# A change to a kernel

A Trainium2 kernel in raw Bass. Each change is traced through the code before it is run; then its result is given, and at the end why.

## The inputs

From the reference program:

~~~python
D_MODEL = 1024
BATCH = 1
SEQ = 1024
DEPTH = 2
N_MIXERS = 2
ROPE_THETA = 500000.0
NORM_EPS = 1e-6
Q_BLOCK = 128
MLA_HEADS = 16
MLA_Q_LORA = 384
MLA_KV_LORA = 256
MLA_NOPE = 64
MLA_ROPE = 32
MLA_V = 64
MLA_QK = MLA_NOPE + MLA_ROPE
MLA_DOWN = MLA_Q_LORA + MLA_KV_LORA + MLA_ROPE
DIFF_HEADS = 8
DIFF_HEAD_DIM = 64
DIFF_V = 2 * DIFF_HEAD_DIM
DIFF_ROPE = DIFF_HEAD_DIM // 4
DIFF_QK_WIDTH = DIFF_HEADS * 2 * DIFF_HEAD_DIM
DIFF_V_WIDTH = DIFF_HEADS * DIFF_V
DIFF_QKV = 2 * DIFF_QK_WIDTH + DIFF_V_WIDTH
D_FF = 2816
CONV_WIDTH = 3
N_MLA_LAYERS = (DEPTH + N_MIXERS - 1) // N_MIXERS
N_DIFF_LAYERS = DEPTH // N_MIXERS
kernel_name = 'hybrid_mla_diffattn_convffn_encoder'
_drawn_inputs = setup_inputs
def setup_inputs(seed: int = 0) -> dict:
    key = jax.random.key(seed)
    ks = jax.random.split(key, 24)
    f32 = jnp.float32
    def dense(k, lead, fan_in, fan_out):
        return jax.random.normal(k, lead + (fan_in, fan_out), f32) * fan_in ** -0.5
    def gain(k, shape):
        return 1.0 + 0.02 * jax.random.normal(k, shape, f32)
    na, nb = (N_MLA_LAYERS,), (N_DIFF_LAYERS,)
    return {
        'x': jax.random.normal(ks[0], (BATCH, SEQ, D_MODEL), f32),
        'positions': jnp.broadcast_to(jnp.arange(SEQ, dtype=jnp.int32), (BATCH, SEQ)),
        'attn_norm_g': gain(ks[1], (DEPTH, D_MODEL)),
        'ffn_norm_g': gain(ks[2], (DEPTH, D_MODEL)),
        'final_norm_g': gain(ks[3], (D_MODEL,)),
        'mla_w_down': dense(ks[4], na, D_MODEL, MLA_DOWN),
        'mla_q_norm_g': gain(ks[5], na + (MLA_Q_LORA,)),
        'mla_kv_norm_g': gain(ks[6], na + (MLA_KV_LORA,)),
        'mla_w_uq': dense(ks[7], na, MLA_Q_LORA, MLA_HEADS * MLA_QK),
        'mla_w_ukv': dense(ks[8], na, MLA_KV_LORA, MLA_HEADS * (MLA_NOPE + MLA_V)),
        'mla_w_o': dense(ks[9], na, MLA_HEADS * MLA_V, D_MODEL),
        'diff_w_qkv': dense(ks[10], nb, D_MODEL, DIFF_QKV),
        'diff_lam_q1': 0.1 * jax.random.normal(ks[11], nb + (DIFF_HEAD_DIM,), f32),
        'diff_lam_k1': 0.1 * jax.random.normal(ks[12], nb + (DIFF_HEAD_DIM,), f32),
        'diff_lam_q2': 0.1 * jax.random.normal(ks[13], nb + (DIFF_HEAD_DIM,), f32),
        'diff_lam_k2': 0.1 * jax.random.normal(ks[14], nb + (DIFF_HEAD_DIM,), f32),
        'diff_w_o': dense(ks[15], nb, DIFF_V_WIDTH, D_MODEL),
        'ffn_w_up': dense(ks[16], (DEPTH,), D_MODEL, 2 * D_FF),
        'ffn_conv_w': jax.random.normal(ks[17], (DEPTH, CONV_WIDTH, 2 * D_FF), f32) * CONV_WIDTH ** -0.5,
        'ffn_conv_b': 0.02 * jax.random.normal(ks[18], (DEPTH, 2 * D_FF), f32),
        'ffn_w_down': dense(ks[19], (DEPTH,), D_FF, D_MODEL),
    }
def setup_inputs(seed=0):
    import zlib
    import numpy as np
    out = dict(_drawn_inputs(seed))
    spreads = {}
    factors = {'final_norm_g': 26.928,
     'mla_q_norm_g': 8.0,
     'mla_kv_norm_g': 8.0,
     'diff_lam_k2': 146.992,
     'ffn_norm_g': 8.0,
     'diff_lam_q1': 14.074,
     'diff_lam_k1': 38.126,
     'diff_lam_q2': 25.392,
     'ffn_conv_b': 8.0,
     'diff_w_qkv': 3.197,
     'diff_w_o': 3.214}
    for name, (base, spread) in spreads.items():
        noise = np.random.default_rng([zlib.crc32(name.encode()), seed]).standard_normal(out[name].shape)
        drawn = base * np.exp(spread * noise) if base else spread * noise
        out[name] = __import__('jax').numpy.asarray(drawn.astype(out[name].dtype))
    for name, factor in factors.items():
        out[name] = (out[name] * factor).astype(out[name].dtype)
    return out
~~~

## The kernel

This version passes the check below. Parts that the changes do not touch are left out, as marked.

~~~python
import math
from contextlib import ExitStack
import numpy as np
import concourse.bass as bass
from concourse import mybir
F32 = mybir.dt.float32
F32R = mybir.dt.float32r
I32 = mybir.dt.int32
ACT = mybir.ActivationFunctionType
ALU = mybir.AluOpType
AX_X = mybir.AxisListType.X
P = 128
D_MODEL = 1024
SEQ = 1024
HALF = 512
KT = D_MODEL // P
QT = SEQ // P
NORM_EPS = 1e-6
ROPE_THETA = 500000.0
MLA_HEADS, MLA_NOPE, MLA_ROPE, MLA_V = 16, 64, 32, 64
MLA_QK = MLA_NOPE + MLA_ROPE
MLA_Q_LORA, MLA_KV_LORA = 384, 256
CQ, CKV = MLA_Q_LORA // P, MLA_KV_LORA // P
MLA_UNITS = CQ + CKV + 1
MLA_SCALE = MLA_QK ** -0.5
DIFF_HEADS, DIFF_DIM = 8, 64
# ... lines 27 to 39 left out
V_COLS = V_CONV_B + 2 * 2 * FT
KB = 1024
HX_AT = 28928
# ... lines 43 to 48 left out
PARTS_AT = LOCAL_LO_AT + 6 * KB
CONV_AT = PARTS_AT + 6 * KB
# ... lines 51 to 54 left out
LATENT_FACTOR_AT = LATENT_AT + 20 * KB
# ... lines 56 to 61 left out
C_COLS = C_ROPE + 4
# ... lines 63 to 71 left out
def need(eng, sem, count):
    if isinstance(count, int) and count <= 0:
        return
    eng.wait_ge(sem, count)
def flat(ap):
    return ap.rearrange("p a n -> p (a n)")
def by_half(buf, first=0):
    return lambda k, half: buf[:, first + k, half * HALF:(half + 1) * HALF]
class Norm:
    def __init__(self, sem, tag, n, width, stat, per_tile=False):
        self.n, self.width, self.stat, self.per_tile = n, width, stat, per_tile
        self.steps = [(k, h) for k in range(n) for h in range(2)] if per_tile else \
# ... lines 84 to 90 left out
    def sum_in(self, x, sq, acc, psum_sum, x_ready=None, sq_total=None):
        self.x, self.sq, self.acc, self.psum_sum, self.x_ready = x, sq, acc, psum_sum, x_ready
        self.sq_total = self.n if sq_total is None else sq_total
    def scale_in(self, x, gain, hi, lo, scaled, psum_rstd, x_ready=None):
        self.x, self.gain, self.hi, self.lo = x, gain, hi, lo
# ... lines 96 to 117 left out
def norm_act(act, nm, between=None):
    for i, (k, half) in enumerate(nm.steps):
# ... lines 120 to 142 left out
    cols = slice(half * HALF, (half + 1) * HALF)
# ... lines 144 to 146 left out
    last = k - len(nm.scaled)
# ... lines 148 to 155 left out
    for k, half in nm.steps:
# ... lines 157 to 162 left out
def norm_pool(pool, nm, between=None):
    for i, (k, half) in enumerate(nm.steps):
# ... lines 165 to 168 left out
def norm_sum(pe, nm, ones, added=None):
    pe.wait_ge(nm.sq_added, nm.n if added is None else added)
    for t in range(QT):
        mm = pe.matmul(nm.psum_sum[:, t:t + 1], nm.acc[:, t * P:(t + 1) * P], ones[:, 0:1],
                       start=(t == 0), stop=(t == QT - 1), skip_group_check=True)
    mm.then_inc(nm.sq_summed, 1)
def norm_sum_halves(pe, nm, ones, others, left):
    last = nm.sq[(nm.n - 1) % len(nm.sq)]
    parts = ((nm.acc, 1, nm.sq_added, others), (nm.acc, 0, nm.sq_added, left), (last, 1, nm.sq_ready, None))
    for i, (squares, half, ready, count) in enumerate(parts):
# ... lines 179 to 197 left out
        self.nm, self.x, self.hh, self.hl, self.gain = nm, x, hh, hl, gain
# ... lines 199 to 202 left out
        self.total = space[:, 0, :]
# ... lines 204 to 230 left out
    def __init__(self, sem, tag, space, used=None, count=lambda n: n, total=0):
        self.raw, self.hi, self.lo = space
        self.total = total
        self.loaded, self.hi_done, self.lo_done = sem(tag + "_loaded"), sem(tag + "_hi_done"), sem(tag + "_lo_done")
        self.used, self.count = used or sem(tag + "_used"), count
def weight_space(sb, tag, tiles=KT):
    return [sb(tag + part, [P, tiles, P], dt) for part, dt in (("_raw", F32), ("_hi", F32R), ("_lo", F32R))]
class Ahead:
    def __init__(self, slots, sources):
        self.slots, self.sources = slots, sources
    def load(self, sp, old):
        for w, last, source in zip(self.slots, old, self.sources):
            if last:
                sp.wait_ge(last.hi_done, last.total)
                sp.wait_ge(last.lo_done, last.total)
            sp.dma_start(w.raw[:], source).then_inc(w.loaded, 16)
    def split_high(self, act, old):
        act.wait_ge(old[0].used, old[0].count(old[0].total))
        for w in self.slots:
            split_high(act, w, 0)
    def split_low(self, pool):
        for w in self.slots:
            split_low(pool, w, 0)
# ... lines 254 to 257 left out
def split_high(act, w, n, used=None):
    act.wait_ge(w.loaded, 16 * (n + 1))
    if not (isinstance(n, int) and n == 0):
        act.wait_ge(w.used, w.count(n) if used is None else used)
    act.activation(w.hi[:], w.raw[:], ACT.Copy).then_inc(w.hi_done, 1)
def split_low(pool, w, n):
    pool.wait_ge(w.hi_done, n + 1)
    pool.tensor_tensor(w.lo[:], w.raw[:], w.hi[:].bitcast(F32), ALU.subtract).then_inc(w.lo_done, 1)
def wait_weight(pe, w, n):
    pe.wait_ge(w.hi_done, n + 1)
    pe.wait_ge(w.lo_done, n + 1)
def three_passes(pe, out, w_hi, w_lo, x_hi, x_lo, start, stop):
    pe.matmul(out, w_hi, x_hi, start=start, stop=False)
    pe.matmul(out, w_hi, x_lo, start=False, stop=False)
    return pe.matmul(out, w_lo, x_hi, start=False, stop=stop)
# ... lines 273 to 277 left out
        self.steps = 0
# ... lines 279 to 301 left out
def rope_pool(pool, r, latent_table, diff_tables):
    for value, table in ((1.0, latent_table[:]), (1.0, diff_tables[0]), (0.0, diff_tables[1])):
        pool.memset(table, value).then_inc(r.filled, 1)
def rope_sines(act, r, cst, tables, which):
    sign = cst[:, C_ROPE + 3:C_ROPE + 4]
    for i in which:
        table, to, rows = tables[i]
        act.activation(table[to, :], r.ang[rows, :], ACT.Sin, scale=sign[rows, :]).then_inc(r.table_done, 1)
def rope_tables(latent_table, diff_tables):
    parts = [(latent_table, slice(64, P), slice(64, P))]
# ... lines 312 to 317 stand in the diff
        def sb(name, shape, dt):
            return c.enter_context(nc.sbuf_tensor(tag + name, shape, dt))
        def sem(name):
            return nc.alloc_semaphore(name=tag + name)
        o_raw = sb("o_raw", [P, KT, SEQ], F32) if outputs is None else outputs
        x_loaded, x_spilled = sem("x_loaded"), sem("x_spilled")
        o_loaded = [sem(f"o_loaded{k}") for k in range(KT)] if outputs is None else None
        o_hi, o_lo = sem("o_hi"), sem("o_lo")
        out_added = sem("out_added")
        warm = nc.alloc_sbuf_tensor_at(tag + "warm", [P, 1], F32, offset=WARM_AT if outputs is None else THIRD_RAW_AT - 4 * KB)
        acc = [c.enter_context(nc.psum_tensor(f"{tag}acc{s}", [P, SEQ], F32)) for s in range(2)]
        sq = [sb(f"sq{i}", [P, SEQ], F32) for i in range(2)]
        sq_acc = sb("sq_acc", [P, SEQ], F32)
        third_at = (THIRD_RAW_AT, THIRD_HI_AT) if outputs is None else (THIRD_RAW_AT, X_OUT_AT + 20 * KB)
        third = [nc.alloc_sbuf_tensor_at(tag + "third" + part, [P, KT, P], dt, offset=at) for part, dt, at in
                 (("_raw", F32, third_at[0]), ("_hi", F32R, third_at[1]), ("_lo", F32R, third_at[1] + 4 * KB))]
        slots = slots + [WeightSlot(sem, "third", third)]
        left_ready = sem("left_ready")
        total = c.enter_context(nc.psum_tensor(tag + "total", [P, SEQ], F32))
# ... lines 337 to 342 stand in the diff
            rstd = c.enter_context(nc.psum_tensor(tag + "rstd", [P, SEQ], F32))
            nm.scale_in(lambda k: o_raw[:, k, :], lambda k: 1.0 - LAM_INIT,
                        by_half(hh), by_half(hl), [q[:] for q in scaled],
                        [rstd[:], total[:]], x_ready=lambda e, k: e.wait_ge(o_loaded[k], 16))
        block = c.enter_context(nc.Block())
        @block.sync
        def _(sp):
            if outputs is None:
                for k in range(KT):
                    sp.dma_start(o_raw[:, k, :], attn_dram[k]).then_inc(o_loaded[k], 16)
# ... lines 353 to 366 left out
        def _(act):
# ... lines 368 to 377 stand in the diff
                act.activation(sq[m % 2][:], out_norm.x(m), ACT.Square).then_inc(out_norm.sq_ready, 1)
            def split(m):
                split_high(act, slots[m % 3], m // 3)
# ... lines 381 to 396 left out
        def _(pool):
# ... lines 398 to 402 left out
            ahead.split_low(pool)
        @block.vector
        def _(dve):
# ... lines 406 to 417 stand in the diff
                dve.tensor_tensor(x[:, m, :], x[:, m, :], acc[m % 2][:], ALU.add).then_inc(out_added, 1)
            def add_last(half):
# ... lines 420 to 422 left out
                else:
                    dve.wait_ge(slots[(KT - 1) % 3].used, (KT - 1) // 3 + 1)
                xm = x[:, KT - 1, cols]
                dve.tensor_tensor(xm, xm, acc[1][:, cols], ALU.add).then_inc(out_added, 1)
# ... lines 427 to 444 left out
        def _(pe):
            ident = cst[:, C_IDENT:C_IDENT + P]
            if normed:
                norm_spread(pe, nm, ident)
            def column(m, half, k):
                w, cols = slots[m % 3], slice(half * HALF, (half + 1) * HALF)
                return three_passes(pe, acc[m % 2][:, cols], w.hi[:, k, :], w.lo[:, k, :], hh[:, k, cols], hl[:, k, cols],
                                    k == 0, k == KT - 1)
# ... lines 453 to 464 stand in the diff
                        column(s, half, k)
                for k, half in steps[-2:]:
                    parts_ready(k, half)
                for s in range(2):
                    for k, half in steps[-2:]:
                        mm = column(s, half, k)
                    mm.then_inc(slots[s].used, 1)
# ... lines 472 to 486 left out
        self.hi_done, self.lo_done, self.total, self.used, self.count = hi_done, lo_done, total, used, count
# ... lines 488 to 510 left out
        def sem(name):
            return nc.alloc_semaphore(name=f"up{layer}_{name}")
# ... lines 513 to 517 left out
        value = [at("value_hi", [P, KT, P], F32R, PARTS_AT), at("value_lo", [P, KT, P], F32R, CONV_AT + 4 * KB)]
        first, second = slice(0, 4), slice(4, 8)
        self.hi, self.lo = [{"A11": spaces[0][i][:, first, :], "A12": spaces[0][i][:, second, :],
                             "S3": spaces[1][i][:, first, :], "A22": spaces[1][i][:, second, :],
                             "S1": local[:, 0], "S2": local[:, 1], "S4": local[:, 2]}
                            for i, local in ((1, local_hi), (2, local_lo))]
# ... lines 524 to 527 left out
        first, second = slice(0, 4), slice(4, 8)
        gate, value = self.raw[par]
# ... lines 530 to 548 left out
class UpAhead:
    def __init__(self, blocks, up_dram):
        self.blocks, self.up_dram = blocks, up_dram
    def load(self, sp, old):
        for s in range(2):
            sp.wait_ge(old[s].hi_done, old[s].total)
            sp.wait_ge(old[s].lo_done, old[s].total)
            sp.dma_start(self.blocks.raw[0][s], self.up_dram[s]).then_inc(self.blocks.plain[s].loaded, 16)
        for s in range(2):
            sp.dma_start(self.blocks.raw[1][s], self.up_dram[2 + s]).then_inc(self.blocks.raw_loaded[1], 16)
    def split_high(self, act, old):
        split_high(act, self.blocks.plain[1], 0)
        act.wait_ge(self.blocks.summed, 3)
        for name in ("S4", "S2", "S1"):
            block_high(act, self.blocks, 1, 1, name)
        act.wait_ge(old[0].used, old[0].count(old[0].total))
        split_high(act, self.blocks.plain[0], 0)
    def split_low(self, pool):
        add_sums(pool, self.blocks, 1, 1, 32)
        split_low(pool, self.blocks.plain[1], 0)
        for name in ("S4", "S2", "S1"):
            block_low(pool, self.blocks, 1, 1, name)
        split_low(pool, self.blocks.plain[0], 0)
def ffn_phase(nc, layer, x, x_out, x_dram, y_dram, up_dram, down_dram, vecs, cst, ones, nm, out_norm, unscaled, blocks, spaces,
              ahead):
    tag = f"ffn{layer}_"
    with ExitStack() as c:
        def at(name, shape, dt, offset):
            return nc.alloc_sbuf_tensor_at(tag + name, shape, dt, offset=offset)
        def sem(name):
            return nc.alloc_semaphore(name=tag + name)
# ... lines 580 to 586 left out
        ps = c.enter_context(nc.psum_tensor(tag + "ps", [P, 8 * HALF], F32))
# ... lines 588 to 590 left out
        BANK_D, BANK_F, BANK_B, BANK_E = range(4, 8)
# ... lines 592 to 594 left out
        value = ps[:, BANK_D * HALF:(BANK_F + 1) * HALF]
# ... lines 596 to 1090 left out
        def sem(name):
            return nc.alloc_semaphore(name=tag + name)
# ... lines 1093 to 1099 left out
        slots = slots + [WeightSlot(sem, "third", third)]
# ... lines 1101 to 1105 left out
        total, spare = psum("total", HALF), psum("spare", HALF)
        rstd = psum("rstd", SEQ)
        total_cols = total[:, 0:QT]
        nm = Norm(sem, "mn", KT, D_MODEL, stat[0])
# ... lines 1110 to 1119 left out
        nm.psum_rstd = [rstd[:]]
# ... lines 1121 to 1310 left out
class ValueWeights:
    def __init__(self, nc, source):
        def sem(name):
            return nc.alloc_semaphore(name="values_" + name)
        self.source = source
        self.hi = nc.alloc_sbuf_tensor_at("values_hi", [P, CKV, MLA_HEADS * MLA_V], F32R, offset=VALUE_HI_AT)
        self.raw = nc.alloc_sbuf_tensor_at("values_raw", [P, CKV, MLA_HEADS * MLA_V], F32, offset=VALUE_LO_AT)
        self.lo = nc.alloc_sbuf_tensor_at("values_lo", [P, CKV, MLA_HEADS * MLA_V], F32R, offset=VALUE_LO_AT)
# ... lines 1319 to 1321 left out
    def split_high(self, act):
        act.wait_ge(self.loaded, 16)
        act.activation(self.hi[:], self.raw[:], ACT.Copy).then_inc(self.hi_done, 1)
    def split_low(self, pool):
        pool.wait_ge(self.hi_done, 1)
        pool.tensor_tensor(self.lo[:], self.raw[:], self.hi[:].bitcast(F32), ALU.subtract).then_inc(self.lo_done, 1)
def mla_attention_phase(nc, lat, table, q_dram, key_dram, cst, outputs, s_ps, factor, nkv, value, wq, wk, proj_ready, ahead):
    tag = "mat_"
    LAG_T, LAG_V = 2, 5
    HT = QT
    Q_PARTS = ({0: (0, 0, 2), 2: (0, 2, 3), 4: (1, 0, 2), 6: (1, 2, 3)}, {0: (0, 0, 3), 2: (1, 0, 3)})
    Q_SLOTS = ((2, 6), (0, 2))
    V_SLOTS, K_SLOTS, ODD_KEY_SLOT, Q_SPLIT, K_SPLIT = (0, 4), (4, 6), 1, 3, 5
    VALUE_UNITS = 2 * QT
    with ExitStack() as c:
        def sb(name, shape, dt):
            return c.enter_context(nc.sbuf_tensor(tag + name, shape, dt))
        def sem(name):
            return nc.alloc_semaphore(name=tag + name)
        def psum(name, cols):
            return c.enter_context(nc.psum_tensor(tag + name, [P, cols], F32))
# ... lines 1343 to 1348 left out
        pt_hi = [sb(f"pt_hi{i}", [P, QT, 2 * P], F32R) for i in range(2)]
        pt_lo = [sb(f"pt_lo{i}", [P, QT, 2 * P], F32R) for i in range(2)]
# ... lines 1351 to 1357 left out
        o_ps, proj_ps = psum("o", HALF), psum("proj", HALF)
        scores_ready, max_ready, shift_ready, exp_done, inv_ready, probs_scaled = [
            sem(n) for n in ("scores_ready", "max_ready", "shift_ready", "exp_done", "inv_ready",
                             "probs_scaled")]
        turned, pt_hi_done, pt_lo_done, o_ready, o_part_done, o_added = [
            sem(n) for n in ("turned", "pt_hi_done", "pt_lo_done", "o_ready", "o_part_done",
                             "o_added")]
        proj_taken, proj_act, q_hi_done, q_lo_done, v_zero, passed_on = [
            sem(n) for n in ("proj_taken", "proj_act", "q_hi_done", "q_lo_done", "v_zero",
                             "passed_on")]
        v_hi_done, v_lo_done, odd_key_hi, odd_key_lo = [
            sem(n) for n in ("v_hi_done", "v_lo_done", "odd_key_hi", "odd_key_lo")]
        key_turned, key_summed, key_hi, key_lo = [
# ... lines 1371 to 1376 stand in the diff
            return 3 * h + (2 + half)
        def head_values(h, parity):
            return outputs[:, bass.ds((h - parity) // 2, 1), :].rearrange("p a (k m) -> p (a k) m", m=P) \
# ... lines 1380 to 1407 left out
        def _(act):
# ... lines 1409 to 1427 left out
            def turn_back(n, t, pair):
# ... lines 1429 to 1431 left out
                for half in range(2):
                    act.wait_ge(turned, 2 * n + (half + 1))
                    act.activation(pt[:, 4 * half:4 * half + 4, (t % 2) * P:(t % 2 + 1) * P],
                                   turn_ps[half][:].rearrange("p (k m) -> p k m", m=P),
                                   ACT.Copy).then_inc(pt_hi_done, 1)
            def take_o(p):
                act.wait_ge(o_ready, p + 1)
                act.activation(o_part[0:64, :], o_ps[64:P, 0:2 * P], ACT.Copy).then_inc(o_part_done, 1)
            def head(h, parity, first, last):
# ... lines 1441 to 1456 stand in the diff
                if scores and parity == 0 and t == ODD_KEY_SLOT:
                    take_odd_key(h)
                if scores and parity == 0 and t in V_SLOTS:
                    b = V_SLOTS.index(t)
                    take_v(h + b, b)
                if scores and more and parity == 1 and t in K_SLOTS:
# ... lines 1463 to 1470 stand in the diff
                if t == Q_SPLIT:
                    split_high(act, wq[parity], (h - parity) // 2 + 1, use_q(h, parity, 1) + 1)
                elif parity == 0:
                    split_high(act, wk, h // 2 + 1, use_k(h, 1) + 1)
            def values_out(j):
                act.wait_ge(values_ready, j + 1)
                act.activation(*value_tiles(j), ACT.Copy).then_inc(values_act, 1)
# ... lines 1478 to 1500 left out
        def _(pool):
# ... lines 1502 to 1506 left out
            def head(h, parity, first, last):
                for t in range(HT):
# ... lines 1509 to 1517 left out
                    if not last and t in Q_SLOTS[parity]:
                        low_q(h + 1, 1 - parity, Q_SLOTS[parity].index(t))
                    if parity == 0 and t == ODD_KEY_SLOT:
                        low_odd_key(h)
# ... lines 1522 to 1527 stand in the diff
                        if t == K_SPLIT and parity == 0:
                            split_low(pool, wk, h // 2 + 1)
            def low_odd_key(h):
# ... lines 1531 to 1536 stand in the diff
                                   v[parity][:, :, MLA_V:2 * MLA_V].bitcast(F32), ALU.subtract).then_inc(v_lo_done, 1)
            norm_low(pool, nkv, 0, 1, nkv.lo_even)
            low_q(0, 0, 0)
            for b in range(2):
# ... lines 1541 to 1547 stand in the diff
                dve.wait_ge(proj_ready, use_q(h, parity, half) + 1)
                need(dve, q_lo_done, 2 * h + half)
# ... lines 1550 to 1557 left out
            def add_output(h, parity, t):
                p = 4 * h + (t - LAG_V) // 2
                rows = 64 * (parity if t >= LAG_V else 1 - parity)
                q0 = ((t - LAG_V) // 2) % 4 * 2 * P
                tile = pair_of(h, parity) - (t < LAG_V and parity == 0)
                dve.wait_ge(o_part_done, p + 1)
                out = flat(outputs[:, bass.ds(tile, 1), q0:q0 + 2 * P])
                dve.tensor_tensor(out[rows:rows + 64, :], o_ps[0:64, 0:2 * P],
                                  o_part[0:64, :], ALU.add).then_inc(o_added, 1)
            def slot(h, parity, t, n, first, scores, more):
# ... lines 1568 to 1574 left out
                                      ALU.mult).then_inc(shift_ready, 1)
                if not (first and t == 0) and (scores or t == 0):
# ... lines 1577 to 1582 stand in the diff
                    for half in range(2):
                        dve.wait_ge(pt_hi_done, 2 * m + (half + 1))
# ... lines 1585 to 1591 stand in the diff
                    dve.wait_ge(v_lo_done, h + 2)
                    add_output(h, parity, LAG_V)
# ... lines 1594 to 1631 left out
        def _(pe):
            def project(w, content, base, total, half, free, first=0, end=None):
# ... lines 1634 to 1641 left out
                if end == total:
                    mm.then_inc(proj_ready, 1)
            def give_q(h, parity, half, first=0, end=CQ):
# ... lines 1645 to 1650 stand in the diff
                    if t == 0:
                        if parity == 0:
# ... lines 1653 to 1661 left out
                    for half in range(2):
                        cols = slice(half * HALF, (half + 1) * HALF)
                        mm = three_passes(pe, s_ps[t % 2][:, cols], q_hi[parity][:, q0:q0 + P],
# ... lines 1665 to 1670 stand in the diff
                    if first and t == LAG_T:
                        pe.wait_ge(values_act, QT)
                        pe.wait_ge(values_dve, QT)
                    for half in range(2):
                        need(pe, pt_lo_done, 2 * m + (half - 1))
                        for k in range(4):
                            key = (4 * half + k) * P
# ... lines 1678 to 1699 stand in the diff
                    give_k(h + 1, K_SLOTS.index(t))
            def head(h, parity, first, last):
                for t in range(HT):
                    slot(h, parity, t, HT * h + t, first, True, not last)
            def value_unit(j):
                key = (j // 2) * P
                cols = slice(HALF * (j % 2), HALF * (j % 2) + HALF)
                if j == 0:
                    pe.wait_ge(value.hi_done, 1)
# ... lines 1709 to 1742 left out
                value_unit(j)
            pairs(pe, head)
            for t in range(LAG_V - 1):
                slot(MLA_HEADS, 0, t, HT * MLA_HEADS + t, False, False, False)
def latent_attention(nc, space, weight_spaces, x_dram, pos_dram, vecs_dram, consts_dram, down_dram, q_dram, key_dram, value_dram, table_dram,
                     vecs, cst, ones, ahead):
    def sem(name):
        return nc.alloc_semaphore(name=name)
    slots = [WeightSlot(sem, f"mdn_w{i}", weight_spaces[i], total=(2, 3)[i]) for i in range(2)]
    proj_ready = sem("mat_proj_ready")
    wq = [WeightSlot(sem, f"mat_wq{b}", [part[:, first:first + CQ, :] for part in weight_spaces[0]], proj_ready,
                     lambda n: 6 * n, total=MLA_HEADS // 2) for b, first in ((0, 0), (1, CQ + CKV))]
    wk = WeightSlot(sem, "mat_wk", [part[:, CQ:CQ + CKV, :] for part in weight_spaces[0]], proj_ready)
    value = ValueWeights(nc, value_dram)
    with ExitStack() as c:
        def sb(name, shape, dt):
            return c.enter_context(nc.sbuf_tensor(name, shape, dt))
        lat = Latent(sb)
        table = sb("lat_table", [P, SEQ], F32)
        stat = nc.alloc_sbuf_tensor_at("lat_stat", [P, QT], F32, offset=LATENT_STAT_AT + 64)
        s_ps = [c.enter_context(nc.psum_tensor(f"lat_s{i}", [P, SEQ], F32)) for i in range(2)]
        nkv = Norm(sem, "kvn", CKV, MLA_KV_LORA, stat)
        with nc.sbuf_tensor("mdn_hh", [P, KT, SEQ], F32R) as hh, nc.sbuf_tensor("mdn_hl", [P, KT, SEQ], F32R) as hl:
            raw = nc.alloc_sbuf_tensor_at("mdn_raw", [P, CQ + CKV, SEQ], F32, offset=LATENT_AT)
            factor = nc.alloc_sbuf_tensor_at("mdn_factor", [P, SEQ], F32, offset=LATENT_FACTOR_AT)
            mla_down_phase(nc, space, hh, hl, down_dram, x_dram, pos_dram, vecs_dram, consts_dram, table_dram, vecs, cst, ones, lat, table,
                           raw, factor, s_ps, nkv, value, slots, Ahead([wq[0], wk, wq[1]], [q_dram[0], key_dram[0], q_dram[1]]))
        mla_attention_phase(nc, lat, table, q_dram, key_dram, cst, space, s_ps, factor, nkv, value, wq, wk,
                            proj_ready, ahead)
def diff_attention_phase(nc, x, hh, hl, w_dram, table_dram, lam_dram, x_dram, attn_dram, vecs, cst, ones, nm, unscaled, pending,
                         o_norm, slots, proj_ready, ahead):
    tag = "dif_"
    LAG_V = 5
    HT = QT
    with ExitStack() as c:
        def sb(name, shape, dt):
            return c.enter_context(nc.sbuf_tensor(tag + name, shape, dt))
        def sem(name):
            return nc.alloc_semaphore(name=tag + name)
        def psum(name, cols):
            return c.enter_context(nc.psum_tensor(tag + name, [P, cols], F32))
        pt = sb("pt", [P, 4, QT, 2 * P], F32R)
        pt_hi, pt_lo = [pt[:, i] for i in (0, 1)], [pt[:, i] for i in (2, 3)]
        wkv, wq = slots
# ... lines 1787 to 1793 left out
        factor = sb("factor", [P, SEQ], F32)
# ... lines 1795 to 1805 left out
        s_ps = [psum(f"s{i}", SEQ) for i in range(2)]
        turn_ps = [psum(f"turn{i}", HALF) for i in range(2)]
        o_ps, proj_ps = psum("o", HALF), psum("proj", HALF)
        (scores_ready, max_ready, exp_done, inv_ready, ratio_ready, eps_ready, mixed) = [
            sem(n) for n in ("scores_ready", "max_ready", "exp_done", "inv_ready", "ratio_ready",
                             "eps_ready", "mixed")]
        (turned, pt_hi_done, pt_lo_done, o_ready, o_taken, o_stored, x_stored) = [
            sem(n) for n in ("turned", "pt_hi_done", "pt_lo_done", "o_ready", "o_taken", "o_stored",
                             "x_stored")]
# ... lines 1815 to 1822 left out
        nm.acc, nm.psum_sum, nm.psum_rstd = unscaled.total, s_ps[1][:, 0:QT], [s_ps[1][:]]
# ... lines 1824 to 2261 left out
            def values(h, parity, t):
                p, b = 4 * h + (t - LAG_V) // 2, ((t - LAG_V) // 2) % 2
                pe.wait_ge(pt_lo_done, 4 * p + 4)
                if t == LAG_V:
                    need(pe, sums_taken, h)
                    pe.wait_ge(proj_taken, bank(h, TURN1) + 1)
                need(pe, o_taken, p)
                for k in range(QT):
                    tile = v_tile(k, parity if t >= LAG_V else 1 - parity)
                    mm = three_passes(pe, o_ps[:, 0:2 * P], v_hi[:, tile, :], v_lo[:, tile, :],
                                      pt_hi[b][:, k, :], pt_lo[b][:, k, :], k == 0, k == QT - 1)
                mm.then_inc(o_ready, 1)
# ... lines 2274 to 2390 left out
def encoder_trunk(nc, x, pos, vecs_in, consts_in, mla_down, mla_q, mla_keys, mla_values, mla_o, up0, down0, diff_qkv,
# ... lines 2392 to 2396 left out
    with ExitStack() as c:
        def sb(name, shape, dt):
            return c.enter_context(nc.sbuf_tensor(name, shape, dt))
        vecs, cst, ones = sb("vecs", [P, V_COLS], F32), sb("cst", [P, C_COLS], F32), sb("ones", [P, 1], F32)
        spaces = [weight_space(sb, f"weights{i}") for i in range(2)]
        def slots(tag, totals, used=None, counts=(lambda n: n, lambda n: n)):
            return [WeightSlot(lambda n: nc.alloc_semaphore(name=n), f"{tag}_w{i}", spaces[i], used, counts[i],
                               totals[i]) for i in range(2)]
        mo = slots("mo", (3, 3))
        heads_scope = ExitStack()
        heads_space = heads_scope.enter_context(nc.sbuf_tensor("heads", [P, KT, SEQ], F32, side="right"))
        with nc.cleanup_on_exit():
            latent_attention(nc, heads_space, spaces, x, pos, vecs_in, consts_in, mla_down, mla_q, mla_keys, mla_values, table_dram,
                             vecs, cst, ones,
                             Ahead(mo, (mla_o[0], mla_o[1])))
        def norm(name, width=D_MODEL, per_tile=False):
            stat = sb(name + "_stat", [P, QT * KT if per_tile else QT], F32)
            return Norm(lambda n: nc.alloc_semaphore(name=n), name, KT, width, stat, per_tile)
        ffn0_norm, diff_norm, ffn1_norm, final_norm = [
# ... lines 2416 to 2418 left out
        up_blocks = [UpBlocks(nc, layer, spaces) for layer in range(2)]
# ... lines 2420 to 2422 left out
        hh, hl = sb("hh", [P, KT, SEQ], F32R), sb("hl", [P, KT, SEQ], F32R)
        def x_in(layer):
            return nc.alloc_sbuf_tensor_at(f"x_in{layer}", [P, KT, SEQ], F32, offset=X_IN_AT)
        xs = x_in(0)
        with nc.cleanup_on_exit():
            project_phase(nc, "mo_", xs, hh, hl, mla_o, cst, ones, None, heads_space, x, x_spill, None, ffn0_norm,
                          mo, UpAhead(up_blocks[0], up0))
        heads_scope.close()
        with nc.sbuf_tensor("x_first", [P, KT, SEQ], F32) as x_first:
            unscaled = Unscaled(diff_norm, lambda n: nc.alloc_semaphore(name=n), x_first, hh, hl,
                                lambda k: vecs[:, V_ATTN_G + KT * DIFF_LAYER + k:V_ATTN_G + KT * DIFF_LAYER + k + 1])
# ... lines 2434 to 2464 left out
    values = ukv[:, :, MLA_NOPE:].reshape(CKV, P, MLA_HEADS * MLA_V).transpose(1, 0, 2)
# ... lines 2466 to 2501 left out
    down, q_heads, key_pairs, values = pack_mla(w["mla_w_down"][0], w["mla_w_uq"][0], w["mla_w_ukv"][0])
# ... lines 2503 to 2523 left out
~~~

## The check

Each version is built for the chip and then run in the instruction-level simulator with its race detector on. The run must end, and the outputs must be finite and agree with the reference within bounds. A version can fail by a data race, a semaphore race, a deadlock, NaN or inf, wrong values, a read of memory that it has not written, or a refusal by the build. The simulator fills memory that was never written with NaN and refuses most reads of bytes that still belong to an earlier tile.

## Change 1, to the kernel above

~~~diff
--- before.py
+++ after.py
@@ -312,6 +312,7 @@
     for rows, table in ((slice(0, 32), diff_tables[0]), (slice(32, 64), diff_tables[1])):
         parts += [(table, slice(q, q + 32), rows) for q in (0, 64)]
     return parts
+EARLY_SPLITS, EARLY_PRODUCTS = 5, 2
 def project_phase(nc, tag, x, hh, hl, w_dram, cst, ones, attn_dram, outputs, x_dram, spill_dram, nm, out_norm, slots,
                   ahead):
     with ExitStack() as c:
@@ -337,6 +338,7 @@
         out_norm.sum_in(lambda k: flat(x[:, bass.ds(k, 1), :]), [q[:] for q in sq], sq_acc[:], total[:, 0:QT],
                         sq_total=KT + 1)
         normed = nm is not None
+        own_splits = [(k, half) for half in range(2) for k in range(KT)][EARLY_SPLITS:]
         if normed:
             scaled = [nc.alloc_sbuf_tensor_at(f"{tag}scaled{i}", [P, SEQ], F32, offset=RAW_AT + 4 * SEQ * i)
                       for i in range(3)]
@@ -368,10 +370,9 @@
             if normed:
                 norm_act(act, nm)
             else:
-                for k in range(KT):
-                    act.activation(hh[:, k, 0:HALF], o_raw[:, k, 0:HALF], ACT.Copy).then_inc(o_hi, 1)
-                for k in range(KT):
-                    act.activation(hh[:, k, HALF:SEQ], o_raw[:, k, HALF:SEQ], ACT.Copy).then_inc(o_hi, 1)
+                for k, half in own_splits:
+                    cols = slice(half * HALF, (half + 1) * HALF)
+                    act.activation(hh[:, k, cols], o_raw[:, k, cols], ACT.Copy).then_inc(o_hi, 1)
             act.activation(warm[:], ones[:, 0:1], ACT.Sqrt)
             def square(m):
                 act.wait_ge(out_added, m + 1)
@@ -406,12 +407,11 @@
             if normed:
                 norm_dve(dve, nm)
             else:
-                for half in range(2):
-                    for k in range(KT):
-                        cols = slice(half * HALF, (half + 1) * HALF)
-                        dve.wait_ge(o_hi, KT * half + k + 1)
-                        dve.tensor_tensor(hl[:, k, cols], o_raw[:, k, cols], hh[:, k, cols].bitcast(F32),
-                                          ALU.subtract).then_inc(o_lo, 1)
+                for i, (k, half) in enumerate(own_splits):
+                    cols = slice(half * HALF, (half + 1) * HALF)
+                    dve.wait_ge(o_hi, i + 1)
+                    dve.tensor_tensor(hl[:, k, cols], o_raw[:, k, cols], hh[:, k, cols].bitcast(F32),
+                                      ALU.subtract).then_inc(o_lo, 1)
             dve.wait_ge(x_loaded, 16)
             def add(m):
                 dve.wait_ge(slots[m % 3].used, m // 3 + 1)
@@ -453,12 +453,12 @@
             def first_units():
                 for s in range(2):
                     wait_weight(pe, slots[s], 0)
-                steps = nm.steps if normed else [(k, half) for half in range(2) for k in range(KT)]
+                steps = nm.steps if normed else [(k, half) for half in range(2) for k in range(KT)][EARLY_PRODUCTS:]
                 def parts_ready(k, half):
                     if normed:
                         norm_wait(pe, nm, k, half)
-                    else:
-                        pe.wait_ge(o_lo, KT * half + k + 1)
+                    elif (k, half) in own_splits:
+                        pe.wait_ge(o_lo, own_splits.index((k, half)) + 1)
                 for k, half in steps[:-2]:
                     parts_ready(k, half)
                     for s in range(2):
@@ -1371,6 +1371,9 @@
             sem(n) for n in ("key_turned", "key_summed", "key_hi", "key_lo")]
         values_ready, values_act, values_dve = [sem(n) for n in ("values_ready", "values_act", "values_dve")]
         value_banks = [turn_ps[0], turn_ps[1], o_ps]
+        early_hh, early_hl = [nc.alloc_sbuf_tensor_at(tag + "early_" + n, [P, KT, SEQ], F32R, offset=at)
+                              for n, at in (("hh", HX_AT), ("hl", HX_AT + 32 * KB))]
+        early_hi, early_lo = sem("early_hi"), sem("early_lo")
         def use_q(h, parity, half):
             return 3 * h + parity + half
         def use_k(h, half):
@@ -1441,16 +1444,24 @@
                 for t in range(HT):
                     n = HT * h + t
                     slot(h, parity, t, n, first, scores=True, more=not last)
+            def early_high(k):
+                act.wait_ge(o_added, 8 * k + 8)
+                act.activation(early_hh[:, k, 0:HALF], outputs[:, k, 0:HALF], ACT.Copy).then_inc(early_hi, 1)
             def slot(h, parity, t, n, first, scores, more):
+                if not scores and t == 1:
+                    take_o(4 * h + (t - LAG_V) // 2)
                 if not (first and t < LAG_T) and (scores or t < LAG_T):
                     turn_back(n - LAG_T, (t - LAG_T) % HT, 4 * h + (t - LAG_T) // 2)
+                if not scores and t == 1:
+                    for k in range(EARLY_PRODUCTS, EARLY_SPLITS):
+                        early_high(k)
                 if scores:
                     col = parity * HT + t
                     act.wait_ge(shift_ready, n + 1)
                     need(act, turned, 2 * n - 6)
                     act.activation(probs[t % 4][:], s_ps[t % 2][:], ACT.Exp, bias=shift[:, col:col + 1],
                                    scale=MLA_SCALE, accum_out=row_sum[:, col:col + 1]).then_inc(exp_done, 1)
-                if t % 2 == 1 and not (first and t < LAG_V):
+                if t % 2 == 1 and not (first and t < LAG_V) and (scores or t != 1):
                     take_o(4 * h + (t - LAG_V) // 2)
                 if scores and more and t in Q_SLOTS[parity]:
                     take_q(h + 1, 1 - parity, Q_SLOTS[parity].index(t))
@@ -1463,8 +1474,12 @@
                     take_k(h + 1, K_SLOTS.index(t))
                 if scores and more and t in (Q_SPLIT, K_SPLIT):
                     split_next(h, parity, t)
-                if scores and not more and t == 7:
-                    ahead.split_high(act, (wq[0],))
+                if scores and not more and t in (1, 2):
+                    if t == 1:
+                        act.wait_ge(wq[0].used, wq[0].count(wq[0].total))
+                    split_high(act, ahead.slots[t - 1], 0)
+                if scores and not more and t in (3, 4):
+                    early_high(t - 3)
             def split_next(h, parity, t):
                 if isinstance(h, int) and h + 2 >= MLA_HEADS:
                     return
@@ -1522,6 +1537,10 @@
                     if parity == 0 and t in V_SLOTS:
                         b = V_SLOTS.index(t)
                         low_v(h + b, b)
+                    if last and t in (2, 3):
+                        split_low(pool, ahead.slots[t - 2], 0)
+                    if last and t in (4, 5):
+                        early_low(t - 4)
                     if not (isinstance(h, int) and h + 2 >= MLA_HEADS):
                         if t == Q_SPLIT:
                             split_low(pool, wq[parity], (h - parity) // 2 + 1)
@@ -1531,6 +1550,10 @@
                 pool.wait_ge(odd_key_hi, h // 2 + 1)
                 pool.tensor_tensor(lat.key_lo[1][0:64, :], k32[0:64, :], lat.key_hi[1][0:64, :].bitcast(F32),
                                    ALU.subtract).then_inc(odd_key_lo, 1)
+            def early_low(k):
+                pool.wait_ge(early_hi, k + 1)
+                pool.tensor_tensor(early_hl[:, k, 0:HALF], outputs[:, k, 0:HALF], early_hh[:, k, 0:HALF].bitcast(F32),
+                                   ALU.subtract).then_inc(early_lo, 1)
             def low_v(h, parity):
                 pool.wait_ge(v_hi_done, h + 1)
                 pool.tensor_tensor(v[parity][:, :, 2 * MLA_V:3 * MLA_V], head_values(h, parity),
@@ -1541,7 +1564,8 @@
                 pool.memset(v[b][:, :, 0:MLA_V].bitcast(F32), 0.0).then_inc(v_zero, 1)
             low_q(0, 0, 1)
             pairs(pool, head)
-            ahead.split_low(pool)
+            for k in range(EARLY_PRODUCTS, EARLY_SPLITS):
+                early_low(k)
         @block.vector
         def _(dve):
             def take_q(h, parity, half):
@@ -1577,6 +1601,8 @@
                     col = (parity * HT + t - 1) % (2 * HT)
                     dve.wait_ge(exp_done, n)
                     dve.reciprocal(inv_sum[:, col:col + 1], row_sum[:, col:col + 1]).then_inc(inv_ready, 1)
+                if not scores and t == 1:
+                    add_output(h, parity, t)
                 if not (first and t < LAG_T) and (scores or t < LAG_T):
                     m, tm = n - LAG_T, (t - LAG_T) % HT
                     b = (tm // 2) % 2
@@ -1585,7 +1611,7 @@
                         part = (slice(None), slice(4 * half, 4 * half + 4), slice((tm % 2) * P, (tm % 2 + 1) * P))
                         dve.tensor_tensor(pt_lo[b][part], turn_ps[half][:].rearrange("p (k m) -> p k m", m=P),
                                           pt_hi[b][part].bitcast(F32), ALU.subtract).then_inc(pt_lo_done, 1)
-                if t % 2 == 1 and not (first and t < LAG_V) and not (parity == 0 and t == LAG_V):
+                if t % 2 == 1 and not (first and t < LAG_V) and not (parity == 0 and t == LAG_V) and (scores or t != 1):
                     add_output(h, parity, t)
                 if parity == 0 and t == LAG_V + 1:
                     dve.wait_ge(v_hi_done, h + 2)
@@ -1645,6 +1671,31 @@
                 project(wq[parity], (h - parity) // 2, 0, CQ, half, use_q(h, parity, half), first, end)
             def give_k(h, half):
                 project(wk, h // 2, CQ, CKV, half, use_k(h, half))
+            def values(h, parity, t, first):
+                p = 4 * h + (t - LAG_V) // 2
+                b = ((t - LAG_V) // 2) % 2
+                pe.wait_ge(pt_lo_done, 4 * p + 4)
+                if t == LAG_V:
+                    pe.wait_ge(v_lo_done, h + 1)
+                if first and t == LAG_V:
+                    pe.wait_ge(v_zero, 2)
+                need(pe, o_added, p)
+                vh = v[parity if t >= LAG_V else 1 - parity]
+                for k in range(QT):
+                    pe.matmul(o_ps[:, 0:2 * P], vh[:, k, MLA_V:3 * MLA_V], pt_hi[b][:, k, :],
+                              start=(k == 0), stop=False)
+                    mm = pe.matmul(o_ps[:, 0:2 * P], vh[:, k, 0:2 * MLA_V], pt_lo[b][:, k, :],
+                                   start=False, stop=(k == QT - 1))
+                mm.then_inc(o_ready, 1)
+            def early_products():
+                for w in ahead.slots:
+                    wait_weight(pe, w, 0)
+                pe.wait_ge(exp_done, HT * MLA_HEADS)
+                for k in range(EARLY_PRODUCTS):
+                    pe.wait_ge(early_lo, k + 1)
+                    for s, w in enumerate(ahead.slots):
+                        three_passes(pe, s_ps[s][:, 0:HALF], w.hi[:, k, :], w.lo[:, k, :], early_hh[:, k, 0:HALF],
+                                     early_hl[:, k, 0:HALF], k == 0, False)
             def slot(h, parity, t, n, first, scores, more):
                 if scores:
                     q0 = t * P
@@ -1665,6 +1716,8 @@
                                           q_lo[parity][:, q0:q0 + P], lat.key_hi[parity][:, cols],
                                           lat.key_lo[parity][:, cols], True, True)
                     mm.then_inc(scores_ready, 1)
+                if not scores and t == 1:
+                    values(h, parity, t, first)
                 if not (first and t < LAG_T) and (scores or t < LAG_T):
                     m, tm = n - LAG_T, (t - LAG_T) % HT
                     pe.wait_ge(probs_scaled, m + 1)
@@ -1678,22 +1731,10 @@
                             mm = pe.transpose(turn_ps[half][:, k * P:(k + 1) * P],
                                               probs[tm % 4][:, key:key + P], cst[:, C_IDENT:C_IDENT + P])
                         mm.then_inc(turned, 1)
-                if t % 2 == 1 and not (first and t < LAG_V):
-                    p = 4 * h + (t - LAG_V) // 2
-                    b = ((t - LAG_V) // 2) % 2
-                    pe.wait_ge(pt_lo_done, 4 * p + 4)
-                    if t == LAG_V:
-                        pe.wait_ge(v_lo_done, h + 1)
-                    if first and t == LAG_V:
-                        pe.wait_ge(v_zero, 2)
-                    need(pe, o_added, p)
-                    vh = v[parity if t >= LAG_V else 1 - parity]
-                    for k in range(QT):
-                        pe.matmul(o_ps[:, 0:2 * P], vh[:, k, MLA_V:3 * MLA_V], pt_hi[b][:, k, :],
-                                  start=(k == 0), stop=False)
-                        mm = pe.matmul(o_ps[:, 0:2 * P], vh[:, k, 0:2 * MLA_V], pt_lo[b][:, k, :],
-                                       start=False, stop=(k == QT - 1))
-                    mm.then_inc(o_ready, 1)
+                if not scores and t == 1:
+                    early_products()
+                if t % 2 == 1 and not (first and t < LAG_V) and (scores or t != 1):
+                    values(h, parity, t, first)
                 if scores and more and t in Q_PARTS[parity]:
                     give_q(h + 1, 1 - parity, *Q_PARTS[parity][t])
                 if scores and more and parity == 1 and t in K_SLOTS:
~~~

### Trace

1. Hunks in order.
- Constants: `EARLY_SPLITS, EARLY_PRODUCTS = 5, 2`.
- `own_splits`: the 16 (k, half) pairs without the first five, 11 entries from (5,0).
- Project ACT and DVE: split only `own_splits` into `hh`/`hl`; `o_hi`, `o_lo` count to 11.
- Project PE: `steps` drops (0,0), (1,0); waits on `o_lo` only for own pairs; banks of `acc[0]`, `acc[1]`.
- Attention: `early_hh` at `HX_AT`, `early_hl` 32 KB above; semaphores `early_hi`, `early_lo`.
- ACT: `early_high`; tail t=1 `take_o` moved first; `split_high` of `ahead.slots` moved to t=1,2 of the last head.
- Pool: `split_low` at t=2,3, `early_low` at t=4,5 and after the loop.
- DVE: tail t=1 `add_output` moved first.
- PE: `values` factored out; `early_products` writes `s_ps[s][:, 0:HALF]`; tail t=1 reordered.

2. Project counts. Own order is (5,0), (6,0), (7,0), (0,1) to (7,1). DVE waits `o_hi >= i + 1`, 1 to 11. PE at (5,0) waits `o_lo >= 1`, at (7,1) `>= 11`, equal to the increments. `steps[-2:]` is still (6,1), (7,1). The normed call keeps `nm.steps`. The counts agree.

3. Accumulation across phases. Does `acc[s][:, 0:HALF]` continue what `early_products` began? The first project matmul on half 0 is now k=2 with `start` = `k == 0` false. `s_ps` are two [P, 1024] fp32 tensors, two banks each, the first PSUM allocations in `latent_attention`; `acc` are the first two in `project_phase`, same shape and order, after `s_ps` is released. The printed order points to banks 0-1 and 2-3 for both. The Trainium skill, PSUM — Partial Sum Buffer, states that the written-bits belong to physical PSUM, are shared by aliasing tensors, and that a first matmul clears only the bank of its output. `early_products` starts at k=0 in banks 0 and 2, setting bits on 512 columns; half 1 starts at (0,1) in banks 1 and 3 and leaves them alone. Attention uses 4 + 2 (`turn_ps`) + 2 banks; later `values` writes go to `o_ps`. The last score write precedes `early_products` in PE order, and that page has matmuls completing in program order. The sum holds given that placement.

4. Aliasing of `early_hh`/`early_hl` with `hh`/`hl`. Pairs (2,0) to (4,0) are read by project PE from `hh[:, k, cols]`, written only under the early names. Each tensor is 8 x 1024 x 4 = 32768 bytes, so `hl` directly after `hh` matches `HX_AT + 32 * KB`. Is `hh` at 28928? Two weight spaces take 2 x 3 x 4096 = 24576 bytes, leaving 4352 for `vecs`, `cst`, `ones` and the stat tiles, among others, whose sizes are left out; the total cannot be formed. `HX_AT` predates the change. The reads follow the end of the attention block. What else occupies bytes 28928 to 94464 in attention (`lat`, `table`, lines 1343 to 1357) is left out.

5. Span written early. `early_hh[:, k, 0:HALF]` covers 28928 + 4096k for 2048 bytes, k up to 4, ending at 47360; `early_hl` covers 61696 to 80128. k=0,1 are written in head 15 at t=3..5, k=2..4 in the tail. Whether those bytes hold a live tile at that time is decided by the `Latent` layout and the allocation list, both left out. The timing fits latents dead after the last projection and keys dead after the last scores, but no printed line fixes it. This stays open.

6. `early_high` waits. `add_output` has p = 4h + (t-5)//2 and makes `o_added` = p + 1. Output tile k holds heads 2k and 2k+1, pairs 8k to 8k+7, so `o_added >= 8 * k + 8` covers the full tile: 8, 16, then 24, 32, 40, all reached long before head 15 (p = 60 onward). Value data kept in `outputs` through `head_values` is overwritten by then. ACT copy to F32R in SBUF and Pool subtract on SBUF operands are legal; Pool touches no PSUM. `early_hi` increments in order k=0..4 from one engine; `early_low(k)` waits k + 1. `early_lo` reaches 1, 2 before `early_products` needs them.

7. Moved `split_high`. ACT at t=1 of head 15 waits `wq[0].used >= 6 * 8 = 48`. Does `proj_ready` reach 48? Each head pair has six uses: `use_q` = 3h + parity + half, `use_k` = 3h + 2 + half. For h=15, parity 1: q uses 46, 47, so the count ends at 48. Q for head 15 is projected in head 14 (`give_q(h + 1, ...)`), before t=1 of head 15. That wait covers every PE read of `weight_spaces[0]` hi and lo by `wq` and `wk`. `mo[0]` = `spaces[0]`, `mo[1]` = `spaces[1]`. `split_high` waits `w.loaded >= 16`; the place of `ahead.load` on SP is left out. Its printed waits are `hi_done`/`lo_done` of old slots at their totals, the last of them produced by ACT's `split_next` and Pool's `split_low`, which stop at h + 2 >= 16, so before head 14. No cycle shows. `split_low` waits `hi_done >= 1`, which follows the 48 wait, closing the write to `lo`.

8. Pool blocking. Pool at t=2,3 waits on ACT t=1,2; at t=4,5 on ACT t=3,4. ACT's exp at slot t needs `shift_ready`, from scores of t; `turn_back` at t needs `probs_scaled` for t-2 by way of PE. If Pool scales probabilities (lines 1509 to 1517, left out), that work comes earlier in its slot and lags no further than before. Every new Pool wait inside the slots of head 15 points to an earlier ACT slot. The removed `ahead.split_low` and `ahead.split_high` waits all reappear.

9. Tail, h=16, t=1, n=129. p = 64 + (-4)//2 = 62, b = 0. PE `values` waits `pt_lo_done >= 252` and `o_added >= 62`. DVE gives two increments per m; 252 is reached at m=125, slot n=127. `o_added` = 62 comes from p=61 at head 15, t=7. ACT `take_o(62)` waits `o_ready >= 63`, DVE `add_output` waits `o_part_done >= 63`; none depends on the t=1 transposes (m=127), which need `probs_scaled >= 128` and `pt_lo_done >= 253, 254`, from m=126 at t=0. ACT then writes `pt_hi[1]` for tm=7, while `values(62)` reads b=0. At t=3, p=63 waits 256, given by DVE after `add_output(62)`. No cycle, and increments keep the order of p.

10. `s_ps` overwrite. `early_products` waits `exp_done >= 128`, the last exp, from in-order ACT. DVE's max read of each score tile precedes `shift_ready`, which exp waits on. So all readers of both score buffers are finished. Weights are covered by `wait_weight(pe, w, 0)`; the project phase repeats that wait, still satisfied at 1. `stop=False` leaves the group open, which has no effect on the bits.

11. Weighing. No printed line shows a fault. The riskiest new access is the `early_products` write to `s_ps`, closed by `pe.wait_ge(exp_done, HT * MLA_HEADS)`; the early copies are closed by `act.wait_ge(o_added, 8 * k + 8)`. Remaining risks rest on unseen layout: overlap at `HX_AT` with live tiles (a race), then a refused read under the new name `hh` or `acc`, then wrong sums from misplacement. The forecast is a pass.

Verdict before the run: it passes the check (chance of passing: 66 in 100).

### Result

The version read memory that it had not written, or went out of bounds.

~~~text
RuntimeError: Attempt to read data for sbuf tensor hh (id: 79) accessed memory that's potentially conflicting with
  - mat_early_hh_783 (line 1374, 
~~~

## Why change 1 failed

Another version passed the same check. Against the failing version (the hunks that bear on the fault; 4 others are left out):

~~~diff
--- before.py
+++ after.py
@@ -314,7 +314,7 @@
     return parts
 EARLY_SPLITS, EARLY_PRODUCTS = 5, 2
 def project_phase(nc, tag, x, hh, hl, w_dram, cst, ones, attn_dram, outputs, x_dram, spill_dram, nm, out_norm, slots,
-                  ahead):
+                  ahead, acc=None, early=None):
     with ExitStack() as c:
         def sb(name, shape, dt):
             return c.enter_context(nc.sbuf_tensor(tag + name, shape, dt))
@@ -326,7 +326,8 @@
         o_hi, o_lo = sem("o_hi"), sem("o_lo")
         out_added = sem("out_added")
         warm = nc.alloc_sbuf_tensor_at(tag + "warm", [P, 1], F32, offset=WARM_AT if outputs is None else THIRD_RAW_AT - 4 * KB)
-        acc = [c.enter_context(nc.psum_tensor(f"{tag}acc{s}", [P, SEQ], F32)) for s in range(2)]
+        if acc is None:
+            acc = [c.enter_context(nc.psum_tensor(f"{tag}acc{s}", [P, SEQ], F32)) for s in range(2)]
         sq = [sb(f"sq{i}", [P, SEQ], F32) for i in range(2)]
         sq_acc = sb("sq_acc", [P, SEQ], F32)
         third_at = (THIRD_RAW_AT, THIRD_HI_AT) if outputs is None else (THIRD_RAW_AT, X_OUT_AT + 20 * KB)
@@ -448,7 +449,8 @@
                 norm_spread(pe, nm, ident)
             def column(m, half, k):
                 w, cols = slots[m % 3], slice(half * HALF, (half + 1) * HALF)
-                return three_passes(pe, acc[m % 2][:, cols], w.hi[:, k, :], w.lo[:, k, :], hh[:, k, cols], hl[:, k, cols],
+                high, low = early if early and half == 0 and k < EARLY_SPLITS else (hh, hl)
+                return three_passes(pe, acc[m % 2][:, cols], w.hi[:, k, :], w.lo[:, k, :], high[:, k, cols], low[:, k, cols],
                                     k == 0, k == KT - 1)
             def first_units():
                 for s in range(2):
@@ -1371,8 +1373,7 @@
             sem(n) for n in ("key_turned", "key_summed", "key_hi", "key_lo")]
         values_ready, values_act, values_dve = [sem(n) for n in ("values_ready", "values_act", "values_dve")]
         value_banks = [turn_ps[0], turn_ps[1], o_ps]
-        early_hh, early_hl = [nc.alloc_sbuf_tensor_at(tag + "early_" + n, [P, KT, SEQ], F32R, offset=at)
-                              for n, at in (("hh", HX_AT), ("hl", HX_AT + 32 * KB))]
+        early_hh, early_hl = early
         early_hi, early_lo = sem("early_hi"), sem("early_lo")
         def use_q(h, parity, half):
             return 3 * h + parity + half
@@ -2445,11 +2445,14 @@
                                totals[i]) for i in range(2)]
         mo = slots("mo", (3, 3))
         heads_scope = ExitStack()
+        outer_banks = [heads_scope.enter_context(nc.psum_tensor(f"outer{i}", [P, SEQ], F32)) for i in range(2)]
+        early = [nc.alloc_sbuf_tensor_at("early_" + n, [P, KT, SEQ], F32R, offset=at)
+                 for n, at in (("hh", HX_AT), ("hl", HX_AT + 32 * KB))]
         heads_space = heads_scope.enter_context(nc.sbuf_tensor("heads", [P, KT, SEQ], F32, side="right"))
         with nc.cleanup_on_exit():
             latent_attention(nc, heads_space, spaces, x, pos, vecs_in, consts_in, mla_down, mla_q, mla_keys, mla_values, table_dram,
-                             vecs, cst, ones,
-                             Ahead(mo, (mla_o[0], mla_o[1])))
+                             vecs, cst, ones, outer_banks,
+                             Ahead(mo, (mla_o[0], mla_o[1])), early)
         def norm(name, width=D_MODEL, per_tile=False):
             stat = sb(name + "_stat", [P, QT * KT if per_tile else QT], F32)
             return Norm(lambda n: nc.alloc_semaphore(name=n), name, KT, width, stat, per_tile)
@@ -2467,7 +2470,7 @@
         xs = x_in(0)
         with nc.cleanup_on_exit():
             project_phase(nc, "mo_", xs, hh, hl, mla_o, cst, ones, None, heads_space, x, x_spill, None, ffn0_norm,
-                          mo, UpAhead(up_blocks[0], up0))
+                          mo, UpAhead(up_blocks[0], up0), outer_banks, early)
         heads_scope.close()
         with nc.sbuf_tensor("x_first", [P, KT, SEQ], F32) as x_first:
             unscaled = Unscaled(diff_norm, lambda n: nc.alloc_semaphore(name=n), x_first, hh, hl,
~~~

The rule comes from the check's description and the message: most reads of bytes that still belong to an earlier tensor are refused under a new name.

`early_high` writes k = 0 to 4 of half 0 as `mat_early_hh` at `HX_AT`. `hh` is allocated afterwards, and `own_splits` writes it only from (5,0). In `first_units`, `steps` starts at (2,0), so `column` reads `hh[:, k, cols]` on bytes last written as `mat_early_hh`. The message names both tensors but not the instruction, which is likely the first matmul at k = 2. In the original kernel, ACT wrote each of the 16 parts as `hh` before that part was read.

The repair allocates `early` once and passes it to both phases. `high, low = early if early and half == 0 and k < EARLY_SPLITS else (hh, hl)` then reads those five parts under the name that wrote them. This cures the read, because the bytes are read through the tensor that wrote them. `outer_banks` likewise gives the partial sums a single name. Whether `acc` would also have been refused: not run.

The message proves overlap, not equal offsets. If `hh` starts at 28928 and `hl` at 61696, a chip would read the right bytes and only the checker objects. The printed sizes do not settle that.

The trace in hindsight. Step 4 had the fact: pairs (2,0) to (4,0) are read from `hh[:, k, cols]`, "written only under the early names". It then tested only addresses ("Is `hh` at 28928?") and order, assuming that matching bytes suffice. The check's stated refusal applies to this hand-over whatever the alignment. The printed code was enough: `alloc_sbuf_tensor_at(tag + "early_" + n, ...)` against the later `sb("hh", ...)`, with `[EARLY_SPLITS:]` removing the writes.

Step 11 said "No printed line shows a fault", which is false. It ranked this refusal second, as a matter of "unseen layout", though both names and the missing writes stand in printed lines. Its first risk, overlap at `HX_AT` with live tiles, keeps the same offsets in the passing version and raised nothing in the simulator.

Step 3 closed the move from `s_ps` to `acc` on presumed bank placement, the same assumption. The passing version removes it with `outer_banks`. The byte offsets and semaphore counts recount correctly.

To carry over. When writes are moved into an earlier phase under a tensor placed at a fixed offset, list every later read of those bytes and confirm that the reading name is the writing name. A shared address does not satisfy the simulator's ownership check.
